# A change to a kernel

A Trainium2 kernel in Tile. Each change is traced through the code before it is run; then its result is given, and at the end why.

## The inputs

From the reference program:

~~~python
D_MODEL = 1024
BATCH = 1
SEQ = 512
DEPTH = 2
N_A_LAYERS = DEPTH // 2
N_B_LAYERS = DEPTH - N_A_LAYERS
EPS = 1e-6
GDN_HEADS = 6
GDN_DK = 128
GDN_DV = 128
GDN_QK_W = GDN_HEADS * GDN_DK
GDN_V_W = GDN_HEADS * GDN_DV
CONV_K = 4
CHUNK = 64
SWA_HEADS = 12
SWA_KV_HEADS = 2
SWA_DH = 64
SWA_GROUP = SWA_HEADS // SWA_KV_HEADS
SWA_Q_W = SWA_HEADS * SWA_DH
KV_W = SWA_KV_HEADS * SWA_DH
WINDOW = 128
SWA_BLOCK = 128
ROPE_THETA = 500000.0
ROT_DIM = SWA_DH // 4
MEM_LEN = 256
MEM_HEADS = 4
MEM_DH = 64
MEM_W = MEM_HEADS * MEM_DH
D_MIX = GDN_V_W + MEM_W
GDN_IN = 2 * GDN_QK_W + 2 * GDN_V_W + 2 * GDN_HEADS + MEM_W
SWA_IN = SWA_Q_W + MEM_W
D_FF = -(-8 * D_MODEL // (3 * 256)) * 256
kernel_name = "yoco_gdn_swa_sink_memory_trunk"
_drawn_inputs = setup_inputs
def setup_inputs(seed: int = 0) -> dict:
    key = jax.random.key(seed)
    ks = jax.random.split(key, 24)
    f32 = jnp.float32
    def dense(k, shape, fan_in):
        return jax.random.normal(k, shape, f32) * (fan_in ** -0.5)
    def gain(k, shape):
        return 1.0 + 0.02 * jax.random.normal(k, shape, f32)
    x = jax.random.normal(ks[0], (BATCH, SEQ, D_MODEL), f32)
    mem = jax.random.normal(ks[1], (BATCH, MEM_LEN, D_MODEL), f32)
    positions = (jnp.arange(SEQ, dtype=jnp.int32)[None, :]
                 + jax.random.randint(ks[2], (BATCH, 1), 0, 4096, dtype=jnp.int32))
    dt0 = jnp.exp(jax.random.uniform(ks[15], (N_A_LAYERS, GDN_HEADS), f32,
                                     math.log(1e-3), math.log(1e-1)))
    return {
        "x": x,
        "mem": mem,
        "positions": positions,
        "ln_mix": gain(ks[3], (DEPTH, D_MODEL)),
        "ln_ffn": gain(ks[4], (DEPTH, D_MODEL)),
        "ln_mem": gain(ks[5], (D_MODEL,)),
        "w_mem_kv": dense(ks[6], (DEPTH, D_MODEL, 2 * MEM_W), D_MODEL),
        "w_out": dense(ks[7], (DEPTH, D_MIX, D_MODEL), D_MIX),
        "w_gate_up": dense(ks[8], (DEPTH, D_MODEL, 2 * D_FF), D_MODEL),
        "w_down": dense(ks[9], (DEPTH, D_FF, D_MODEL), D_FF),
        "gdn_w_in": dense(ks[10], (N_A_LAYERS, D_MODEL, GDN_IN), D_MODEL),
        "gdn_conv": dense(ks[11], (N_A_LAYERS, CONV_K, 2 * GDN_QK_W + GDN_V_W), CONV_K),
        "gdn_A_log": jnp.log(jax.random.uniform(ks[12], (N_A_LAYERS, GDN_HEADS), f32, 1.0, 16.0)),
        "gdn_dt_bias": dt0 + jnp.log(-jnp.expm1(-dt0)),
        "gdn_norm": gain(ks[13], (N_A_LAYERS, GDN_DV)),
        "swa_w_q": dense(ks[14], (N_B_LAYERS, D_MODEL, SWA_IN), D_MODEL),
        "swa_sinks": 0.5 * jax.random.normal(ks[16], (N_B_LAYERS, SWA_HEADS), f32),
        "ln_kv": gain(ks[17], (D_MODEL,)),
        "w_kv": dense(ks[18], (D_MODEL, 2 * KV_W), D_MODEL),
        "ln_final": gain(ks[19], (D_MODEL,)),
    }
def setup_inputs(seed=0):
    import zlib
    import numpy as np
    out = dict(_drawn_inputs(seed))
    spreads = {}
    factors = {'ln_mix': 3.149,
     'ln_ffn': 2.978,
     'ln_mem': 8.0,
     'gdn_norm': 4.822,
     'swa_sinks': 47.444,
     'ln_kv': 8.0,
     'ln_final': 7.98}
    for name, (base, spread) in spreads.items():
        noise = np.random.default_rng([zlib.crc32(name.encode()), seed]).standard_normal(out[name].shape)
        drawn = base * np.exp(spread * noise) if base else spread * noise
        out[name] = jnp.asarray(drawn.astype(out[name].dtype))
    for name, factor in factors.items():
        out[name] = (out[name] * factor).astype(out[name].dtype)
    return out
~~~

## The kernel

This version passes the check below. Parts that the changes do not touch are left out, as marked.

~~~python
import math
from contextlib import ExitStack, contextmanager
import numpy as np
import concourse.bass as bass
import concourse.tile as tile
from concourse import mybir
F32 = mybir.dt.float32
F32R = mybir.dt.float32r
I32 = mybir.dt.int32
AF = mybir.ActivationFunctionType
ALU = mybir.AluOpType
AX = mybir.AxisListType
PSUM = bass.MemoryType.PSUM
DRAM = bass.MemoryType.DRAM
P = 128
T = 512
D = 1024
KD = D // P
H = 6
NC = 4
NH = H * NC
ML = 256
DFF = 2816
FT = DFF // P
EPS = 1e-6
NEG = -1e30
BASE = 32
NB = P // BASE
LN_EXP = "natural_log_exp_and_others"
SILU_SIN = "silu_and_others"
G_MIX, G_FFN, G_MEM, G_KV, G_FIN = (0, 8), (16, 24), 32, 40, 48
G_CONV = 56
G_GDN = G_CONV + 18 * 4
G_N = G_GDN + 1
C_ID, C_U, C_ONE, C_CAUS, C_BAND = 0, 128, 256, 384, 512
C_SEL, C_INV, C_SIGN = 768, 780, 781
C_N = 782
INV_FREQ = [float.fromhex(s) for s in (
    "0x1.0000000000000p+0", "0x1.8d275e0000000p-3", "0x1.3411900000000p-5", "0x1.ddee9c0000000p-8",
    "0x1.72ba440000000p-10", "0x1.1f91f00000000p-12", "0x1.be21880000000p-15", "0x1.5a0f4e0000000p-17")]
SHUFFLE = list(range(8, 16)) + list(range(8)) + list(range(16, 32))
def _pieces(value, bits, n):
    out = []
    for _ in range(n - 1):
        q = 2.0 ** (math.floor(math.log2(abs(value))) - bits + 1)
        p = math.floor(value / q) * q
        out.append(p)
        value -= p
    out.append(float(np.float32(value)))
    return out
def constants():
# ... lines 52 to 57 left out
    c[:, C_BAND:C_BAND + P] = np.where(i[None, :] > i[:, None], 0.0, NEG)
    c[:, C_BAND + P:C_BAND + 2 * P] = np.where(i[None, :] <= i[:, None], 0.0, NEG)
    for e in range(12):
        c[e, C_SEL + e] = 1.0
        c[32 + e, C_SEL + e] = 1.0
    for p in range(P):
        if p % 64 < 16:
            c[p, C_INV] = INV_FREQ[p % 8]
            c[p, C_SIGN] = -1.0 if p % 64 < 8 else 1.0
    return c
class Builder:
    def __init__(self, tc, a):
        self.tc, self.nc, self.a = tc, tc.nc, a
        self.n = 0
        self.table, self.table_ins, self.table_users = None, None, []
    def t(self, pool, shape, dtype=F32, tag=None, bufs=None, name=None):
        self.n += 1
        nm = f"{name or tag}_{self.n}"
        kw = {}
        if tag is not None:
            kw["tag"] = tag
        if bufs is not None:
            kw["bufs"] = bufs
        return pool.tile(shape, dtype, name=nm, **kw)
    @contextmanager
    def banks(self, **bufs):
        with self.tc.tile_pool(name="ps", bufs=1, space=PSUM, reuse_waits="tile") as pool:
            self.pp, self.pbufs = pool, bufs
            yield
    def bank(self, tag, shape=(P, T)):
        return self.t(self.pp, list(shape), F32, tag, self.pbufs[tag])
    def nosync(self, ins, after):
        self.tc.add_manual_dep(
            ins, after.name,
            mybir.DependencyInfo(mybir.DependencyClass.NoSync, mybir.DependencyReason.DATA),
            reason="order of activations")
    def use(self, table):
        if self.table == table:
            return
        pre = self.nc.scalar.preload_act_table_set(table).ins
        if self.table_ins is not None:
            self.nosync(pre, self.table_ins)
        for u in self.table_users:
            self.nosync(pre, u)
        self.table, self.table_ins, self.table_users = table, pre, []
    def fn(self, out, in_, func, **kw):
        ins = self.nc.scalar.activation(out, in_, func, **kw).ins
        self.nosync(ins, self.table_ins)
        self.table_users.append(ins)
        return ins
    def copy(self, out, in_, **kw):
        self.copied = self.nc.scalar.activation(out, in_, AF.Copy, **kw).ins
    def square(self, out, in_):
        return self.nc.scalar.activation(out, in_, AF.Square).ins
    def mm(self, out, lhsT, rhs, start=True, stop=True):
        self.nc.tensor.matmul(out, lhsT, rhs, start=start, stop=stop)
    def tr(self, out, in_):
        k = in_.shape[0]
        self.nc.tensor.transpose(out, in_, self.ident[:k, :k])
    def tt(self, eng, out, a, b, op):
        return eng.tensor_tensor(out=out, in0=a, in1=b, op=op).ins
    def stt(self, out, in0, scalar, in1, op0, op1):
        self.nc.vector.scalar_tensor_tensor(out=out, in0=in0, scalar=scalar, in1=in1, op0=op0, op1=op1)
    def ts(self, out, in0, s1, op0, s2=None, op1=None):
        kw = {} if op1 is None else {"op1": op1}
        self.nc.vector.tensor_scalar(out=out, in0=in0, scalar1=s1, scalar2=s2, op0=op0, **kw)
    def pair(self, pool, tag=None, bufs=None):
        if tag is None:
            tag, bufs = "", KD
        return tuple(self.t(pool, [P, T], F32R, tag + p, bufs) for p in "hl")
    def split(self, src, hi, lo, eng=None):
        self.copy(hi, src)
        self.tt(eng or self.nc.vector, lo, src, hi.bitcast(F32), ALU.subtract)
    def split_gain(self, src, gain, hi, lo):
        self.copy(hi, src, scale=gain)
        self.stt(lo, src, gain, hi.bitcast(F32), ALU.mult, ALU.subtract)
    def load(self, src, pool=None, bufs=2):
        raw = self.t(pool or self.wpool, [P, D], F32, "wraw", bufs)[:, :src.shape[1]]
        self.nc.sync.dma_start(raw, src)
        return raw
    def weight(self, src, eng=None, raw=None, parts=1, pool=None):
        raw = self.load(src) if raw is None else raw
        n = raw.shape[1]
        hi = self.t(pool or self.wpool, [P, D], F32R, "whi", 3)[:, :n]
        lo = self.t(pool or self.wpool, [P, D], F32R, "wlo", 3)[:, :n]
        for i in range(parts):
            s = slice(i * n // parts, (i + 1) * n // parts)
            self.split(raw[:, s], hi[:, s], lo[:, s], eng or self.weng)
        return hi, lo
    def mm3(self, ps, w, k, act, start, stop):
        (wh, wl), (ah, al) = w, act
        s = slice(k * P, (k + 1) * P)
        self.mm(ps, wh[:, s], ah, start, False)
        self.mm(ps, wh[:, s], al, False, False)
        self.mm(ps, wl[:, s], ah, False, stop)
    def project(self, src, acts, tag="pj", order=range(KD)):
        w = self.weight(src)
        ps = self.bank(tag)
        for n, k in enumerate(order):
            self.mm3(ps, w, k, acts[k], n == 0, n == KD - 1)
        return ps
    def rsqrt(self, out, in_, mean, eps=None):
        self.fn(out, in_, AF.Ln, scale=1.0 / mean, bias=self.eps if eps is None else eps)
        self.fn(out, out, AF.Exp, scale=-0.5)
    def rstd_of(self, tiles, pool, out, eng=None, after=None):
        acc = None
        for x in tiles:
            sq = self.t(pool, [P, x.shape[1]], F32, "sq", 4)
            ins = self.square(sq, x)
            if after is not None:
                self.nosync(ins, after)
            if acc is None:
                acc = sq
            else:
                nxt = self.t(pool, [P, x.shape[1]], F32, "sqa", 2)
                self.tt(eng or self.nc.vector, nxt, acc, sq, ALU.add)
                acc = nxt
        ps = self.bank("g")[:, :x.shape[1]]
        self.mm(ps, self.ones, acc)
        self.rsqrt(out, ps, D)
        return acc
    def build(self):
        tc, nc, a = self.tc, self.nc, self.a
        with ExitStack() as st:
            opened = lambda name, **kw: tc.tile_pool(name=name, bufs=1, reuse_waits="tile", **kw)
            pool = lambda name, **kw: st.enter_context(opened(name, **kw))
            cp = pool("const")
            self.wpool, self.apool = pool("w"), pool("acta")
            self.dpool = pool("scratch", space=DRAM)
            self.load_constants(cp)
            self.weng = nc.vector
            with opened("layer0", side="right") as self.mpool:
                with self.banks(pj=3, g=2, sc=3):
                    with opened("early", side="right") as ep:
                        self.mem_and_norm(ep)
                        self.gates(ep)
                    with opened("gdn", side="right") as gp:
                        mix = self.gdn(gp)
                    self.bpool, xp = pool("actb"), pool("x")
                    self.x = [self.t(xp, [P, T], F32, f"x{k}") for k in range(KD)]
                    for k in range(KD):
                        nc.sync.dma_start(self.x[k], a["xT"][:, k, :])
                    self.rstd, self.cosT, self.sinT = (self.t(xp, [P, T], F32, n) for n in ("rstd", "cosT", "sinT"))
                    h = self.output(xp, 0, mix, self.bpool)
                with opened("ffn0", side="right") as fp, self.banks(pj=4, g=4):
                    self.ffn(fp, xp, 0, h, self.apool, rope=True)
            with self.banks(pj=2, g=2, pt=2, sc=2):
                with opened("swa", side="right") as sp:
                    mix = self.swa(sp)
                h = self.output(xp, 1, mix, self.apool)
            with opened("ffn1", side="right") as fp, self.banks(pj=4, g=4):
                self.ffn(fp, xp, 1, h, self.bpool)
    def load_constants(self, cp):
        nc, a = self.nc, self.a
        c = self.t(cp, [P, C_N], F32, "consts")
        g = self.t(cp, [P, G_N], F32, "gains")
        s = self.t(cp, [P, 24], F32, "small")
        nc.sync.dma_start(g, a["gains"])
        self.consts, self.gains, self.small = c, g, s
        self.ident = c[:, C_ID:C_ID + P]
        self.U = c[:, C_U:C_U + P]
# ... lines 219 to 226 left out
    def fetch_constants(self):
        self.nc.sync.dma_start(self.consts, self.a["consts"])
        self.nc.sync.dma_start(self.small, self.a["small"].partition_broadcast(P))
    def gain(self, base, k):
        return self.gains[:, base + k:base + k + 1]
    def mem_and_norm(self, ep):
# ... lines 233 to 237 left out
        self.use(LN_EXP)
        early = lambda src: self.load(src, ep, 6)
        raw = [self.t(ep, [P, D], F32, "wraw", 6)]
        for k in range(0, KD, 2):
            nc.sync.dma_start(mem[:, k:k + 2, :], a["memT"][:, k:k + 2, :])
            if k < 4:
                s = slice(k // 2 * T, (k // 2 + 1) * T)
                nc.sync.dma_start(raw[0][:, s], a["wmk"][0, 0][:, s])
        raw += [early(s) for s in (a["wmk"][0, 1], a["wmv"][0, 0], a["wmv"][0, 1])]
        self.fetch_constants()
        for k in range(KD):
            self.split_gain(mem[:, k, :], self.gain(G_MEM, k), mh[:, k, :], ml[:, k, :])
        raw += [early(s) for s in (a["wmk"][1, 0], a["wmk"][1, 1])]
        nc.sync.dma_start(x[:, 0:2, :], a["xT"][:, 0:2, :])
        raw += [early(s) for s in (a["wmv"][1, 0], a["wmv"][1, 1])]
        for k in range(2, KD, 2):
            nc.sync.dma_start(x[:, k:k + 2, :], a["xT"][:, k:k + 2, :])
        self.kept = {}
        mr = self.t(ep, [P, ML], F32, "mr")
        mc = self.t(ep, [P, 2], F32, "mc")
        xr = self.xr = self.t(self.mpool, [P, T], F32, "xr")
        mem_stats = lambda after: self.memory_stats(ep, mem, mr, mc, after)
        def keys(layer):
            ps, ks = [], []
            for m in range(2):
                w = self.weight(None, nc.vector, raw[4 * layer + m], 1 if m + layer else 2)
                ps.append(self.bank("pj")[:, :ML])
                for k in range(KD):
                    self.mm3(ps[m], w, k, (mh[:, k, :], ml[:, k, :]), k == 0, k == KD - 1)
            if layer == 0:
                mem_stats(self.copied)
            for m in range(2):
                kt = self.t(ep, [P, ML], F32, "kt", 2)
                self.tt(nc.vector, kt, ps[m], mr, ALU.mult)
                hl = self.keep(kt, layer, "mk", m, ep)
                if layer == 0:
                    ks.append(self.stack_keys(self.mpool, *hl, f"ms{m}"))
            return ks
        def values(layer):
            vs = []
            w = [self.weight(None, nc.vector, raw[4 * layer + 2 + j]) for j in range(2)]
            for j in range(2):
                ps = self.bank("pj")[:, :ML]
                s = slice(j * P, (j + 1) * P)
                for k in range(KD):
                    wh, wl = w[k // 4]
                    c = slice((k % 4) * ML, (k % 4 + 1) * ML)
                    self.mm(ps, mh[:, k, s], wh[:, c], k == 0, False)
                    self.mm(ps, ml[:, k, s], wh[:, c], False, False)
                    self.mm(ps, mh[:, k, s], wl[:, c], False, k == KD - 1)
                vt = self.t(ep, [P, ML], F32, "kt", 2)
                self.copy(vt, ps, scale=mc[:, j:j + 1])
                vs.append(self.keep(vt, layer, "mv", j, self.mpool))
            return vs
        def norm():
            self.h = []
            for k in range(KD):
                self.h.append(self.pair(self.apool))
                self.split_gain(x[:, k, :], self.gain(G_MIX[0], k), *self.h[k])
# ... lines 297 to 308 left out
    def memory_stats(self, ep, mem, mr, mc, after):
        acc = self.rstd_of([mem[:, k, :] for k in range(KD)], ep, mr, after=after)
        pc = self.bank("g")
        for j in range(2):
            self.mm(pc[:, j:j + 1], acc[:, j * P:(j + 1) * P], self.one)
        self.rsqrt(mc, pc[:, 0:2], D)
    def keep(self, src, layer, name, m, pool):
        if layer == 0:
            hl = [self.t(pool, [P, ML], F32R, f"{name}{m}{p}") for p in "hl"]
            self.split(src, *hl)
            return hl
        if m == 0:
            self.kept[name] = self.t(self.dpool, [P, 2, ML], F32, name)
        self.nc.sync.dma_start(self.kept[name][:, m, :], src)
    def fetch(self, sp, name, tag):
        src = self.t(sp, [P, 2 * ML], F32, tag, 2)
        self.nc.sync.dma_start(src, self.kept[name].rearrange("p m i -> p (m i)"))
        hl = [self.t(sp, [P, 2 * ML], F32R, name + p) for p in "hl"]
        self.split(src, *hl)
        return hl
# ... lines 329 to 331 left out
        ps = self.bank("pj")[:64, :]
# ... lines 333 to 377 left out
    def normed(self, m):
        ps = self.project(self.a["win"][m], self.h)
        self.tt(self.nc.vector, ps, ps, self.xr, ALU.mult)
        return ps
    def conv_tile(self, m, out):
        ps = self.normed(m)
        tap = lambda j: self.gains[:, G_CONV + 4 * m + j:G_CONV + 4 * m + j + 1]
        self.copy(out, ps, scale=tap(3))
        for j in (2, 1, 0):
            s = 3 - j
            self.stt(out[:, s:], ps[:, :T - s], tap(j), out[:, s:], ALU.mult, ALU.add)
        return out
    def gdn(self, gp):
# ... lines 391 to 398 left out
        DT = [self.t(gp, [P, NC, P], F32, f"DT{h}") for h in range(H)]
# ... lines 400 to 404 left out
        N = [every[:, h * NC:(h + 1) * NC, :] for h in range(H)]
# ... lines 406 to 476 left out
        AT = DT
# ... lines 478 to 489 left out
        S = [None] * H
# ... lines 491 to 521 left out
    def base_inverse(self, gp, base_in):
# ... lines 523 to 527 left out
        L = big(0)
        nc.sync.dma_start(L.rearrange("p a b -> p (a b)"), base_in.rearrange("n b e -> (n b) e"))
        X = big(1)
# ... lines 531 to 542 left out
        for nm, src in (("basex", X), ("basext", Xt)):
# ... lines 544 to 558 left out
    def solve(self, gp, h, N, X64, Tt):
        X = X64[:, h * NC:(h + 1) * NC, :]
        B = BASE
        part = lambda ps, a, w: ps[:, a * w * NC:(a + 1) * w * NC].rearrange("p (c m) -> p c m", c=NC)
        ps = self.bank("sc")
# ... lines 564 to 577 left out
        ps = self.bank("sc")
        B = 2 * BASE
# ... lines 580 to 588 left out
    def scan_step(self, gp, h, c, S, kn, Tt, kg, vt, qg, AT, br):
# ... lines 590 to 592 left out
        ps = self.bank("sc", [P, 4, P])
        if S is None:
            R = vt[:, c, :]
        else:
            self.mm(ps[:, 0, :], kn[:, s], S)
            R = self.t(gp, [P, P], F32, "R", 3)
# ... lines 599 to 615 left out
    def stack_queries(self, pool, hi, lo, tags=("qs0", "qs1")):
        out = [self.t(pool, [P, T], F32R, t, 3) for t in tags]
        for b in range(2):
            r = slice(64 * b, 64 * b + 64)
            o = slice(64 - 64 * b, 128 - 64 * b)
            self.nc.sync.dma_start(out[b][r].bitcast(F32), hi[r].bitcast(F32))
            self.nc.sync.dma_start(out[b][o].bitcast(F32), lo[r].bitcast(F32))
        return out
# ... lines 624 to 636 left out
    def attention(self, pool, q, kk, vv, m, out, sinks=None):
        nc = self.nc
        win = sinks is not None
        bufs = 2 if "pt" in self.pbufs else 1
# ... lines 641 to 645 left out
        for n0 in range(0, NC, 2):
            for b in range(2):
# ... lines 648 to 656 left out
                if win:
                    for n in (n0, n0 + 1):
                        c0 = 0 if n else P
                        nc.vector.tensor_tensor_reduce(
                            out=sm[n][:, b, c0:], in0=ps[:, n - n0, c0:], in1=self.band[:, c0:], scale=1.0,
                            scalar=NEG, op0=ALU.add, op1=ALU.max, accum_out=mx[:, b * NC + n:b * NC + n + 1])
                else:
                    nc.vector.tensor_reduce(out=mx[:, i:i + 2], in_=ps, op=ALU.max, axis=AX.X)
                    self.ts(nm[:, i:i + 2], mx[:, i:i + 2], -0.125, ALU.mult)
# ... lines 666 to 669 left out
        if win:
            sk = sinks.unsqueeze(2).to_broadcast([P, 2, NC])
            v4 = lambda ap: ap.rearrange("p (b n) -> p b n", b=2)
            self.stt(v4(mx), v4(mx), 0.125, sk, ALU.mult, ALU.max)
            self.ts(nm, mx, -1.0, ALU.mult)
            es = self.t(pool, [P, 2 * NC], F32, "es", 2)
            self.tt(nc.vector, v4(es), v4(nm), sk, ALU.add)
            self.fn(es, es, AF.Exp)
            for n in range(NC):
                c0 = 0 if n else P
                for b in range(2):
                    i = b * NC + n
                    self.fn(sm[n][:, b, c0:], sm[n][:, b, c0:], AF.Exp, scale=0.125, bias=nm[:, i:i + 1],
                            accum_out=den[:, i:i + 1])
            self.tt(nc.vector, den, den, es, ALU.add)
        nc.vector.reciprocal(den, den)
        po = []
        for n in range(NC):
            if n % 2 == 0:
                po.append(self.bank("sc"))
            c0 = P if win and n == 0 else 0
            w = 2 * P - c0
            p = sm[n][:, :, c0:]
            dn = den.rearrange("p (b n) -> p n b", b=2)[:, n, :]
            if n % 2:
                for b in range(2):
                    self.copy(p[:, b], p[:, b], scale=dn[:, b:b + 1])
            else:
                for b in range(2):
                    self.ts(p[:, b], p[:, b], dn[:, b:b + 1], ALU.mult)
            pt = self.bank("pt" if "pt" in self.pbufs else "g", [P, 2, 2, P])
            k0 = c0 // P
            for j in range(k0, 2):
                for b in range(2):
                    self.tr(pt[:, j, b, :], sm[n][:, b, j * P:(j + 1) * P])
            th = self.t(pool, [P, 2, 2, P], F32R, "pth", bufs)
            tl = self.t(pool, [P, 2, 2, P], F32R, "ptl", bufs)
            self.copy(th[:, k0:], pt[:, k0:])
            self.tt(nc.vector, tl[:, k0:], pt[:, k0:], th[:, k0:].bitcast(F32), ALU.subtract)
            o = po[n // 2][:, (n % 2) * 2 * P:(n % 2 + 1) * 2 * P]
            for j in range(k0, 2):
                if win:
                    vh, vl = (x[:, n - 1 + j, :] for x in vv)
                else:
                    vh, vl = (x[:, m * P:(m + 1) * P] for x in vv[j])
                fh = th[:, j].rearrange("p b q -> p (b q)")
                fl = tl[:, j].rearrange("p b q -> p (b q)")
                self.mm(o, vh, fh, j == k0, False)
                self.mm(o, vh, fl, False, False)
                self.mm(o, vl, fh, False, j == 1)
        oh, ol = out
        for half in range(2):
            for b in range(2):
                r = slice(64 * b, 64 * b + 64)
                src = po[half][r].rearrange("p (n b q) -> p n b q", n=2, b=2)[:, :, b, :]
                c = slice(half * 2 * P, (half + 1) * 2 * P)
                hi = oh[r, c].rearrange("p (n q) -> p n q", n=2)
                self.copy(hi, src)
                self.tt(nc.vector, ol[r, c].rearrange("p (n q) -> p n q", n=2), src, hi.bitcast(F32), ALU.subtract)
    def output(self, xp, layer, mix, hpool):
        nc, a = self.nc, self.a
        self.weng = nc.vector
        h = []
        self.acc = None
        for m in range(KD):
            ps = self.project(a["wout"][layer, m], mix, ("pj", "pj", "g", "g")[m % 4],
                              (6, 7, 0, 1, 2, 3, 4, 5))
            self.tt(nc.vector, self.x[m], ps, self.x[m], ALU.add)
            hl = self.pair(hpool)
            self.split_gain(self.x[m], self.gain(G_FFN[layer], m), *hl)
            h.append(hl)
            self.acc = self.accumulate(xp, self.acc, self.x[m], m)
        return h
    def ffn(self, fp, xp, layer, h, apool, rope=False):
        nc, a = self.nc, self.a
        acc = self.acc
        half = FT // 2
        for f0 in (0, half):
            acts = []
            for f in range(f0, f0 + half):
                pg = self.project(a["wgu"][layer, 2 * f], h, "pj")
                pu = self.project(a["wgu"][layer, 2 * f + 1], h, "g")
                if f == 0:
                    self.rstd_from(acc)
                    self.use(SILU_SIN)
                g = self.t(fp, [P, T], F32, "fg", 2)
                self.tt(nc.vector, g, pg, self.rstd, ALU.mult)
                self.fn(g, g, AF.Silu)
                self.tt(nc.gpsimd, g, g, self.rstd, ALU.mult)
                u = self.t(fp, [P, T], F32, "fu", 2)
                self.tt(nc.vector, u, pu, g, ALU.mult)
                hl = self.pair(apool) if f - f0 < KD else self.pair(fp, f"ac{f - f0}")
                self.split(u, *hl)
                acts.append(hl)
                if rope and f == 4:
                    self.rope_tables(fp)
            self.acc = None
            tail = KD - 1 if f0 and layer else KD
            down = lambda m, j, n, **kw: self.weight(a["wdn"][layer, m][:, (f0 + j) * P:(f0 + j + n) * P], **kw)
            for m in range(tail):
                ps = self.bank("pj")
                for j, n in ((0, 6), (6, 5)):
                    w = down(m, j, n)
                    for k in range(n):
                        self.mm3(ps, w, k, acts[j + k], j + k == 0, j + k == half - 1)
                self.tt(nc.vector, self.x[m], ps, self.x[m], ALU.add)
                if f0:
                    self.acc = self.accumulate(xp, self.acc, self.x[m], m)
        if tail < KD:
            w = {m: [down(m, j, n, pool=fp if m == KD - 1 and tail < KD - 1 else None) for j, n in ((0, 6), (6, 5))] for m in range(tail, KD)}
            for t in (slice(0, T // 2), slice(T // 2, T)):
                acc = self.acc[:, t]
                for m in range(tail, KD):
                    ps = self.bank("pj")[:, :T // 2]
                    for k in range(half):
                        self.mm3(ps, w[m][k // 6], k % 6, [x[:, t] for x in acts[k]], k == 0, k == half - 1)
                    x = self.x[m][:, t]
                    self.tt(nc.vector, x, ps, x, ALU.add)
                    self.accumulate(xp, acc, x, m, acc)
                self.final(fp, acc, t)
    def rstd_from(self, acc, t=slice(0, T)):
        self.use(LN_EXP)
        ps = self.bank("g")[:, t]
        self.mm(ps, self.ones, acc)
        self.rsqrt(self.rstd[:, t], ps, D)
    def accumulate(self, pool, acc, x, m, out=None):
        n = x.shape[1]
        sq = self.t(pool, [P, T], F32, "sq", 2)[:, :n]
        self.square(sq, x)
        if acc is None:
            return sq
        nxt = self.t(pool, [P, T], F32, "sqa", 2) if out is None else out
        self.tt(self.nc.vector, nxt, acc, sq, ALU.add)
        return nxt
    def rope_tables(self, pool):
        nc, a = self.nc, self.a
        pi = self.t(pool, [P, T], I32, "rpi")
        nc.sync.dma_start(pi, a["positions"].partition_broadcast(P))
        r = self.t(pool, [P, T], F32, "rr")
        n = self.t(pool, [P, T], F32, "rn")
        nc.vector.tensor_copy(r, pi)
        self.ts(r, r, self.consts[:, C_INV:C_INV + 1], ALU.mult)
        magic = 1.5 * 2.0 ** 23
        for turn in (2 * math.pi * 4096, 2 * math.pi):
            self.ts(n, r, float(np.float32(1.0 / turn)), ALU.mult, magic, ALU.add)
            self.ts(n, n, -magic, ALU.add)
            for part in _pieces(turn, 7, 5):
                self.stt(r, n, -part, r, ALU.mult, ALU.add)
        self.ts(r, r, math.pi * (1 - 1e-7), ALU.min, -math.pi * (1 - 1e-7), ALU.max)
        sn = self.t(pool, [P, T], F32, "rsn")
        self.fn(sn, r, AF.Sin)
        self.ts(self.sinT, sn, self.consts[:, C_SIGN:C_SIGN + 1], ALU.mult)
        self.ts(r, r, math.pi / 2, ALU.add)
        self.ts(n, r, math.pi, ALU.is_gt, -2 * math.pi, ALU.mult)
        self.tt(nc.vector, r, r, n, ALU.add)
        self.ts(r, r, math.pi * (1 - 1e-7), ALU.min, -math.pi * (1 - 1e-7), ALU.max)
        self.fn(self.cosT, r, AF.Sin)
    def rope(self, pool, ps, hi, lo):
        nc = self.nc
        q = self.t(pool, [P, T], F32, "rq", 2)
        s = self.t(pool, [P, T], F32, "rs", 2)
        nc.vector.stream_shuffle(s, ps, SHUFFLE)
        self.tt(nc.vector, q, ps, self.cosT, ALU.mult)
        self.tt(nc.vector, s, s, self.sinT, ALU.mult)
        self.tt(nc.vector, q, q, s, ALU.add)
        self.split(q, hi, lo)
    def swa(self, sp):
        nc, a = self.nc, self.a
        part = lambda t, m: t[:, m * ML:(m + 1) * ML]
        memK = self.stack_keys(sp, *self.fetch(sp, "mk", "rq"), "ms")
        memK = [[[part(t, m) for t in two] for two in memK] for m in range(2)]
        memV = self.fetch(sp, "mv", "rs")
        memV = [[part(t, m) for t in memV] for m in range(2)]
        hk, h, qs, mix = [], [], {}, {}
        for t, base, pool in ((h, G_MIX[1], self.apool), (hk, G_KV, self.bpool)):
            for k in range(KD):
                t.append(self.pair(pool))
                self.split_gain(self.x[k], self.gain(base, k), *t[k])
        sinks = self.small[:, 12:24].rearrange("p (b t) -> p t b", b=2)
        kk, vv = [], []
        def queries(t):
            ps = self.project(a["wq"][t], h)
            if len(qs) == 0:
                self.rstd_from(self.acc)
                for table in (self.cosT, self.sinT):
                    self.tt(nc.vector, table, table, self.rstd, ALU.mult)
            q = self.pair(sp, "q", 1)
            if t < 6:
                self.rope(sp, ps, *q)
            else:
                n = self.t(sp, [P, T], F32, "rq", 2)
                self.tt(nc.vector, n, ps, self.rstd, ALU.mult)
                self.split(n, *q)
            qs[t] = self.stack_queries(sp, *q)
        def keys():
            k = self.pair(sp, "q", 1)
            self.rope(sp, self.project(a["wkv"][0], hk), *k)
            kk.extend(self.stack_keys(sp, *k, "ks"))
        def values():
            ps = self.project(a["wkv"][1], hk)
            v = self.t(sp, [P, T], F32, "rs", 2)
            self.tt(nc.vector, v, ps, self.rstd, ALU.mult)
            vv.append(v)
        def transpose_values():
            v = vv.pop()
            pt = self.bank("g")
            for c in range(NC):
                self.tr(pt[:, c * P:(c + 1) * P], v[:, c * P:(c + 1) * P])
            hl = [self.t(sp, [P, NC, P], F32R, n) for n in ("vh", "vl")]
            flat = lambda ap: ap.rearrange("p c i -> p (c i)")
            self.copy(flat(hl[0]), pt)
            self.tt(nc.vector, flat(hl[1]), pt, flat(hl[0]).bitcast(F32), ALU.subtract)
            vv.extend(hl)
        def attend(t):
            mix[t] = self.pair(self.bpool)
            if t < 6:
                self.attention(sp, qs[t], kk, vv, t, mix[t], sinks[:, t, :])
            else:
                self.attention(sp, qs[t], memK[t - 6], memV, t - 6, mix[t])
        queries(6)
# ... lines 890 to 892 left out
        attend(6)
        transpose_values()
        queries(0)
        attend(7)
        for t in range(6):
            if t < 5:
                queries(t + 1)
            attend(t)
        return [mix[t] for t in range(KD)]
    def final(self, fp, acc, t):
        nc = self.nc
        self.rstd_from(acc, t)
        r = self.rstd[:, t]
        rows = self.a["out"].rearrange("(k p) t -> p k t", p=P)
        for k0 in range(0, KD, 2):
            o = self.t(fp, [P, 2, T // 2], F32, f"fin{k0}", 2)
            for k in (k0, k0 + 1):
                x, y = self.x[k][:, t], o[:, k - k0, :]
                if k0 == 4:
                    self.copy(y, x, scale=self.gain(G_FIN, k))
                    self.tt(nc.gpsimd, y, y, r, ALU.mult)
                else:
                    self.stt(y, x, self.gain(G_FIN, k), r, ALU.mult, ALU.mult)
            nc.sync.dma_start(rows[:, k0:k0 + 2, t], o)
def layout(i):
    f = lambda n: np.ascontiguousarray(i[n])
    cols = lambda v: v.reshape(-1, P).T
    def tiles(w, order=None):
        k, m = w.shape
        t = w.reshape(k // P, P, m // P, P).transpose(2, 1, 0, 3).reshape(m // P, P, k)
        return np.ascontiguousarray(t if order is None else t[order])
    x, mem = f("x")[0], f("mem")[0]
    rows = lambda v: np.ascontiguousarray(v.T.reshape(KD, P, -1).transpose(1, 0, 2))
    mix, ffn = f("ln_mix"), f("ln_ffn")
    conv = f("gdn_conv")[0].reshape(4, 18, P).transpose(2, 1, 0).reshape(P, 72)
    gains = np.concatenate(
        [cols(mix[0]), cols(mix[1]), cols(ffn[0]), cols(ffn[1]), cols(f("ln_mem")), cols(f("ln_kv")),
         cols(f("ln_final")), conv, f("gdn_norm")[0][:, None]], axis=1)
    win = f("gdn_w_in")[0]
# ... lines 932 to 938 left out
    gu = f("w_gate_up")
    pair = [j for t in range(FT) for j in (t, FT + t)]
    return {
        "xT": rows(x), "memT": rows(mem), "positions": f("positions"), "gains": np.ascontiguousarray(gains),
# ... lines 943 to 947 left out
        "wout": np.stack([tiles(wo[0]), tiles(o1)]),
        "wgu": np.stack([tiles(w, pair) for w in gu]),
        "wdn": np.stack([tiles(w) for w in f("w_down")]),
        "wkv": tiles(f("w_kv")),
        "wq": tiles(np.concatenate([q, wq[:, 768:]], axis=1)),
        "consts": constants(),
    }
def kernel(**inputs):
    import concourse.bacc as bacc
    from concourse.bass_utils import run_bass_kernel_spmd
    arrays = layout({k: np.asarray(v) for k, v in inputs.items()})
    nc = bacc.Bacc("TRN2", target_bir_lowering=False, num_devices=1)
    aps = {n: nc.dram_tensor(f"in_{n}", v.shape, mybir.dt.from_np(v.dtype), kind="ExternalInput").ap()
           for n, v in arrays.items()}
    aps["out"] = nc.dram_tensor("out_0_dram", (D, T), F32, kind="ExternalOutput").ap()
    with tile.TileContext(nc) as tc:
        Builder(tc, aps).build()
    r = run_bass_kernel_spmd(nc, [{f"in_{n}": v for n, v in arrays.items()}], core_ids=[0])
    return np.ascontiguousarray(r.results[0]["out_0_dram"].T).reshape(1, T, D)
~~~

## The check

Each version is built for the chip and then run in the instruction-level simulator with its race detector on. The run must end, and the outputs must be finite and agree with the reference within bounds. A version can fail by a data race, a semaphore race, a deadlock, NaN or inf, wrong values, a read of memory that it has not written, or a refusal by the build. The simulator fills memory that was never written with NaN and refuses most reads of bytes that still belong to an earlier tile. Tile gives a tile its slot at its first write; tiles of one tag take their slots in the order in which the code first writes them, while other ready work may be reordered; a deadlock over slots is found when the kernel is built.

## Change 1, to the kernel above

~~~diff
--- before.py
+++ after.py
@@ -70,6 +70,7 @@
         self.tc, self.nc, self.a = tc, tc.nc, a
         self.n = 0
         self.table, self.table_ins, self.table_users = None, None, []
+        self.odd = None
     def t(self, pool, shape, dtype=F32, tag=None, bufs=None, name=None):
         self.n += 1
         nm = f"{name or tag}_{self.n}"
@@ -131,9 +132,10 @@
     def split_gain(self, src, gain, hi, lo):
         self.copy(hi, src, scale=gain)
         self.stt(lo, src, gain, hi.bitcast(F32), ALU.mult, ALU.subtract)
-    def load(self, src, pool=None, bufs=2):
-        raw = self.t(pool or self.wpool, [P, D], F32, "wraw", bufs)[:, :src.shape[1]]
-        self.nc.sync.dma_start(raw, src)
+    def load(self, src, pool=None, bufs=2, n=None):
+        raw = self.t(pool or self.wpool, [P, D], F32, "wraw", bufs)[:, :n or src.shape[1]]
+        if src is not None:
+            self.nc.sync.dma_start(raw, src)
         return raw
     def weight(self, src, eng=None, raw=None, parts=1, pool=None):
         raw = self.load(src) if raw is None else raw
@@ -199,8 +201,8 @@
                         nc.sync.dma_start(self.x[k], a["xT"][:, k, :])
                     self.rstd, self.cosT, self.sinT = (self.t(xp, [P, T], F32, n) for n in ("rstd", "cosT", "sinT"))
                     h = self.output(xp, 0, mix, self.bpool)
-                with opened("ffn0", side="right") as fp, self.banks(pj=4, g=4):
-                    self.ffn(fp, xp, 0, h, self.apool, rope=True)
+            with opened("ffn0", side="right") as fp, self.banks(pj=4, g=4):
+                self.ffn(fp, xp, 0, h, self.apool, rope=True)
             with self.banks(pj=2, g=2, pt=2, sc=2):
                 with opened("swa", side="right") as sp:
                     mix = self.swa(sp)
@@ -743,10 +745,18 @@
     def ffn(self, fp, xp, layer, h, apool, rope=False):
         nc, a = self.nc, self.a
         acc = self.acc
-        half = FT // 2
-        for f0 in (0, half):
-            acts = []
-            for f in range(f0, f0 + half):
+        for f0, f1 in ((0, 12), (12, FT)):
+            last = bool(f0 and layer)
+            acts, u, slots = [], [], []
+            def store():
+                if not slots:
+                    n = self.used
+                    self.used += 1
+                    slots.append(self.pair(apool) if n < KD else self.pair(fp, f"ac{n - KD}"))
+                return slots.pop()
+            self.used = 0
+            quarter = None
+            for f in range(f0, f1):
                 pg = self.project(a["wgu"][layer, 2 * f], h, "pj")
                 pu = self.project(a["wgu"][layer, 2 * f + 1], h, "g")
                 if f == 0:
@@ -756,37 +766,114 @@
                 self.tt(nc.vector, g, pg, self.rstd, ALU.mult)
                 self.fn(g, g, AF.Silu)
                 self.tt(nc.gpsimd, g, g, self.rstd, ALU.mult)
-                u = self.t(fp, [P, T], F32, "fu", 2)
-                self.tt(nc.vector, u, pu, g, ALU.mult)
-                hl = self.pair(apool) if f - f0 < KD else self.pair(fp, f"ac{f - f0}")
-                self.split(u, *hl)
-                acts.append(hl)
+                u.append(self.t(fp, [P, T], F32, "fu", 3))
+                self.tt(nc.vector, u[-1], pu, g, ALU.mult)
+                if len(u) == 2:
+                    acts.append(self.quarters(fp, u, store, last))
+                    u = []
                 if rope and f == 4:
                     self.rope_tables(fp)
             self.acc = None
-            tail = KD - 1 if f0 and layer else KD
-            down = lambda m, j, n, **kw: self.weight(a["wdn"][layer, m][:, (f0 + j) * P:(f0 + j + n) * P], **kw)
-            for m in range(tail):
-                ps = self.bank("pj")
-                for j, n in ((0, 6), (6, 5)):
-                    w = down(m, j, n)
-                    for k in range(n):
-                        self.mm3(ps, w, k, acts[j + k], j + k == 0, j + k == half - 1)
-                self.tt(nc.vector, self.x[m], ps, self.x[m], ALU.add)
-                if f0:
-                    self.acc = self.accumulate(xp, self.acc, self.x[m], m)
-        if tail < KD:
-            w = {m: [down(m, j, n, pool=fp if m == KD - 1 and tail < KD - 1 else None) for j, n in ((0, 6), (6, 5))] for m in range(tail, KD)}
+            tail = KD - 2 if last else KD
+            for m in range(0, tail, 2):
+                self.down(fp, layer, m, f0, f1, acts)
+                for i in (m, m + 1):
+                    if f0:
+                        self.acc = self.accumulate(xp, self.acc, self.x[i], i)
+        if last:
+            n = f1 - f0
+            pieces = [(0, n // 2), (n // 2, n)]
+            w = {m: [self.weight(a["wdn"][layer, m][:, (f0 + i) * P:(f0 + j) * P]) for i, j in pieces] for m in (KD - 2, )}
+            plain = [acts[k // 2]["full"][k % 2] for k in range(n)]
+            ps = self.bank("pj")
+            for k in range(n):
+                self.mm3(ps, w[KD - 2][k // (n // 2)], k % (n // 2), plain[k], k == 0, k == n - 1)
+            self.tt(nc.vector, self.x[KD - 2], ps, self.x[KD - 2], ALU.add)
+            self.acc = self.accumulate(xp, self.acc, self.x[KD - 2], KD - 2)
+            m = KD - 1
+            w = [self.weight(a["wdn"][layer, m][:, (f0 + i) * P:(f0 + j) * P]) for i, j in pieces]
             for t in (slice(0, T // 2), slice(T // 2, T)):
                 acc = self.acc[:, t]
-                for m in range(tail, KD):
-                    ps = self.bank("pj")[:, :T // 2]
-                    for k in range(half):
-                        self.mm3(ps, w[m][k // 6], k % 6, [x[:, t] for x in acts[k]], k == 0, k == half - 1)
-                    x = self.x[m][:, t]
-                    self.tt(nc.vector, x, ps, x, ALU.add)
-                    self.accumulate(xp, acc, x, m, acc)
+                ps = self.bank("pj")[:, :T // 2]
+                for k in range(n):
+                    self.mm3(ps, w[k // (n // 2)], k % (n // 2), [x[:, t] for x in plain[k]], k == 0, k == n - 1)
+                x = self.x[m][:, t]
+                self.tt(nc.vector, x, ps, x, ALU.add)
+                self.accumulate(xp, acc, x, m, acc)
                 self.final(fp, acc, t)
+    def quarters(self, fp, u, store, full):
+        nc = self.nc
+        q = T // 2
+        b11, b12, b21, b22 = u[0][:, :q], u[0][:, q:], u[1][:, :q], u[1][:, q:]
+        two = [self.t(fp, [P, 6 * P], F32, "wsum", 3)[:, :T] for _ in range(2)]
+        t = [x[:, i * q:(i + 1) * q] for x in two for i in range(2)]
+        sub = lambda o, x, y: self.tt(nc.vector, o, x, y, ALU.subtract)
+        sub(t[0], b12, b11)
+        sub(t[1], b22, t[0])
+        sub(t[2], b22, b12)
+        sub(t[3], b21, t[1])
+        out = {}
+        if full or self.odd is None:
+            first = store()
+        else:
+            first = self.odd
+        if full:
+            self.split(u[0], *first)
+            r = slice(0, q)
+        else:
+            r = slice(0, q) if self.odd is None else slice(q, T)
+            self.odd = first if self.odd is None else None
+            self.split(b11, *[x[:, r] for x in first])
+        out[11] = [x[:, r] for x in first]
+        second = store()
+        self.split(u[1], *second)
+        out[21], out[22] = ([x[:, i * q:(i + 1) * q] for x in second] for i in range(2))
+        out["full"] = (first, second)
+        for i in (0, 2):
+            hl = store()
+            self.split(two[i // 2], *hl)
+            out[f"t{i + 1}"], out[f"t{i + 2}"] = ([x[:, j * q:(j + 1) * q] for x in hl] for j in range(2))
+        return out
+    def down(self, fp, layer, m, f0, f1, acts):
+        nc, a = self.nc, self.a
+        n = len(acts)
+        q = T // 2
+        src = lambda i, j: a["wdn"][layer, m + i].rearrange("p (k c) -> p k c", c=P)[:, f0 + j:f1:2, :]
+        def load(i, j):
+            raw = self.load(None, n=n * P) if j else self.t(fp, [P, 6 * P], F32, "wquad", 2)[:, :n * P]
+            nc.sync.dma_start(raw.rearrange("p (k c) -> p k c", c=P), src(i, j))
+            return raw
+        a11, a21, a22, a12 = load(0, 0), load(1, 0), load(1, 1), load(0, 1)
+        def sum(x, y, op):
+            o = self.t(fp, [P, 6 * P], F32, "wsum", 3)[:, :n * P]
+            self.tt(nc.vector, o, x, y, op)
+            return o
+        def product(ps, w, b, start, stop):
+            hl = self.weight(None, raw=w)
+            for k in range(n):
+                self.mm3(ps, hl, k, acts[k][b], start and k == 0, stop and k == n - 1)
+        def add(i, half, ps):
+            x = self.x[m + i][:, half * q:(half + 1) * q]
+            self.tt(nc.vector, x, ps, x, ALU.add)
+        pa, pd, pc = (self.bank(t)[:, :q] for t in ("pj", "pj", "g"))
+        product(pa, a11, 11, True, True)
+        add(0, 0, pa)
+        s1 = sum(a21, a22, ALU.add)
+        product(pd, s1, "t1", True, True)
+        add(1, 1, pd)
+        s2 = sum(s1, a11, ALU.subtract)
+        product(pa, s2, "t2", False, True)
+        add(0, 1, pa)
+        s3 = sum(a11, a21, ALU.subtract)
+        product(pa, s3, "t3", False, True)
+        add(1, 1, pa)
+        product(pc, a12, 21, True, True)
+        add(0, 0, pc)
+        s4 = sum(a12, s2, ALU.subtract)
+        product(pd, s4, 22, False, True)
+        add(0, 1, pd)
+        product(pa, a22, "t4", False, True)
+        add(1, 0, pa)
     def rstd_from(self, acc, t=slice(0, T)):
         self.use(LN_EXP)
         ps = self.bank("g")[:, t]
@@ -803,10 +890,10 @@
         return nxt
     def rope_tables(self, pool):
         nc, a = self.nc, self.a
-        pi = self.t(pool, [P, T], I32, "rpi")
+        pi = self.t(pool, [P, 6 * P], F32, "wquad", 2)[:, :T].bitcast(I32)
         nc.sync.dma_start(pi, a["positions"].partition_broadcast(P))
-        r = self.t(pool, [P, T], F32, "rr")
-        n = self.t(pool, [P, T], F32, "rn")
+        r = self.t(pool, [P, 6 * P], F32, "wsum", 3)[:, :T]
+        n = self.t(pool, [P, 6 * P], F32, "wsum", 3)[:, :T]
         nc.vector.tensor_copy(r, pi)
         self.ts(r, r, self.consts[:, C_INV:C_INV + 1], ALU.mult)
         magic = 1.5 * 2.0 ** 23
@@ -816,7 +903,7 @@
             for part in _pieces(turn, 7, 5):
                 self.stt(r, n, -part, r, ALU.mult, ALU.add)
         self.ts(r, r, math.pi * (1 - 1e-7), ALU.min, -math.pi * (1 - 1e-7), ALU.max)
-        sn = self.t(pool, [P, T], F32, "rsn")
+        sn = self.t(pool, [P, 6 * P], F32, "wquad", 2)[:, :T]
         self.fn(sn, r, AF.Sin)
         self.ts(self.sinT, sn, self.consts[:, C_SIGN:C_SIGN + 1], ALU.mult)
         self.ts(r, r, math.pi / 2, ALU.add)
@@ -905,7 +992,11 @@
         r = self.rstd[:, t]
         rows = self.a["out"].rearrange("(k p) t -> p k t", p=P)
         for k0 in range(0, KD, 2):
-            o = self.t(fp, [P, 2, T // 2], F32, f"fin{k0}", 2)
+            if k0 < 4:
+                o = self.t(fp, [P, T], F32, ("fg", "fu")[k0 // 2], 2 + k0 // 2)
+            else:
+                o = self.t(fp, [P, 6 * P], F32, "wsum", 3)[:, :T]
+            o = o.rearrange("p (k t) -> p k t", k=2)
             for k in (k0, k0 + 1):
                 x, y = self.x[k][:, t], o[:, k - k0, :]
                 if k0 == 4:
~~~

### Trace

1. Hunks in order.
   - `__init__`: new state `self.odd`.
   - `load`: argument `n`, and `src` may be None (tag `wraw`).
   - `build`: `ffn0` leaves the `layer0` block.
   - `ffn`: splits 12 + 10, pairs of tiles, `store()` over `apool` and `ac*`, a new tail for m = 6, 7.
   - `quarters`: tags `wsum` and `fu`, halves of T.
   - `down`: seven products in `pa`, `pd`, `pc` (two `pj` banks, one `g`).
   - `rope_tables`: scratch moves to `wquad`/`wsum`.
   - `final`: output tiles move to `fg`, `fu`, `wsum`.

2. `load`. `[:, :n or src.shape[1]]` with n = 768 or 640 never evaluates `src.shape`. With n None, `src` is always given. `weight(None, raw=w)` takes the width from `raw`. Old callers are unchanged.

3. Weight views. `src(i, j)` takes `f0 + j:f1:2`. For (0, 12) this gives k tiles 0,2,..,10 or 1,3,..,11, six each. For (12, 22) it gives 12,14,..,20 or 13,..,21, five each. `acts` has 6 and 5 entries, and the widths 768 and 640 fit [P, 768] and [P, 1024].

4. Algebra. `quarters` forms T1 = b12-b11, T2 = b22-T1, T3 = b22-b12, and T4 = b21-T2. `down` forms S1 = a21+a22, S2 = S1-a11, S3 = a11-a21, S4 = a12-S2. Then:
   - x[m] left gets a11·b11 + a12·b21, which is right.
   - x[m] right gets (a11·b11 + S2·T2) + (S1·T1 + S4·b22), the Winograd C12.
   - x[m+1] right gets S1·T1 + (a11·b11 + S2·T2 + S3·T3), which is C22.
   - x[m+1] left gets U3 + a22·(b21-T2), which is C21.
   
   The keys match: `two[0]` holds t1, t2 and `two[1]` holds t3, t4.

5. PSUM. Could resuming `pa` with `start=False` after a read lose the sum? The Trainium skill's PSUM page states that the last-matmul flag has no effect and that a matmul without the first flag adds where the bit is set. `pa` and `pd` each own a bank, so no other `start` clears their bits. VectorE reads leave the bits alone, and Tile orders each `add` against the next matmul. This closes.

6. Slots in `down`. `wquad` 2: a11, a21. `wraw` 2: a22, a12. `wsum` 3: s1, s2, s3, then s4 reuses the slot of s1, whose readers (its split and the sum s2) precede s4. The next pair's loads wait for readers already issued. No cycle arises here. `fu` has 3 slots with at most two live plus the next. `wsum` in `quarters` holds two, both read by splits in the same call.

7. Rope and final. At f = 4, `u` holds one tile. Rope takes wquad, wsum, wsum, wquad, and these are read only inside `rope_tables`. `bitcast(I32)` keeps 4 bytes. In `final`, k0 = 0 gives `fg` with 2, k0 = 2 gives `fu` with 3, and k0 = 4, 6 give `wsum`; counts agree with the other users of those tags.

8. Tail. For layer 1, f0 = 12: n = 10, pieces (0,5), (5,10). `k // 5` selects the piece and `k % 5` the block. `acts[k // 2]["full"][k % 2]` is the full tile, valid because `full` splits all of `u[0]`. m = 0, 2, 4 go through `down`, and 6 and 7 go plainly.

9. Store counts. When not full, a pair that opens an odd slot calls `store()` four times, and one that fills it calls three times. First block: 4+3+4+3+4+3 = 21, so n = 0..20, giving eight `apool` pairs and ac0..ac12. The full block: 5·4 = 20.

10. Space during `ffn0`/`ffn1`, bytes per partition:
    - constants about 3136+544+96 = 3776, plus what the omitted lines add
    - w: 8192+12288+12288 = 32768
    - acta and actb: 32768 each
    - x: 16384+6144+4096+4096 = 30720
    - fp: fg 4096, fu 6144, wsum 9216, wquad 6144, ac 13·4096 = 53248, together 78848
    
    The total is 211648. The limit is 208 KiB = 212992, leaving 1344. It fits unless omitted constant tiles exceed that. Moving `ffn0` out of `layer0` is what makes room for it.

11. Lifetime of `self.odd`. It is set to None only in `__init__`. `ffn` resets `self.used` and an unused `quarter`, but not `self.odd`. Trips, layer 0:
    - f0 = 0, pair 0: None, so `first = store()`, r = left, odd = first. Pair 1: r = right, odd = None. After six pairs it is None.
    - f0 = 12, `last = bool(12 and 0)` = False, so the non-full path is used. Five pairs: set, clear, set, clear, set. It ends holding the `first` of pair 4.

12. Which tile is that? Stores in this block: pair 0 takes n = 0..3, pair 1 4..6, pair 2 7..10, pair 3 11..13, pair 4 starts at n = 14. `self.pair(fp, f"ac{14 - 8}")` is the `ac6` pair in pool `ffn0`. That pool closes with its `with`, before `swa` opens.

13. Next use. Layer 1, f0 = 0: `last` is False and `if full or self.odd is None` is false, so `first = self.odd`. Then `r = slice(q, T)` and `self.split(b11, *[x[:, r] for x in first])` writes the right half of `ffn0`'s `ac6`, and `out[11]` is read by `product(pa, a11, 11, ...)` in every `down` of that block. Could a reset intervene? None appears between the two `ffn` calls, nor in the printed part of `swa`.

14. Consequence. Tile's release of a tile depends on all its accessors. The accessors of this `ac6` now include layer 1's split and the matmuls of `down`. Pools `swa` and `ffn1` open on the same right side over `ffn0`'s bytes. `ffn1` alone needs 78848 of about 80 KiB there, so its tiles must lie over the old `ac6`, whichever order its tags take. Such a tile needs the old `ac6` released. That release waits for the layer-1 `down` matmuls. Those wait for all `ffn1` activation tiles of the block, one of which (or the scratch that makes them) sits on the held bytes. If a `swa` tile overlaps, the cycle is wider still: layer 1's `b11` depends on the output of `swa`. Either way no slot can be given.

15. If the builder instead fixed the release at pool exit without later accessors, the same bytes would be overwritten by `ffn1` tiles before `down` reads them, and the result would be an earlier-tile access or wrong values. Neither route gives a pass.

16. Weighing. The algebra, banks, slots and space close. The stale `self.odd`, left by an odd count of five pairs in layer 0, is certain on every schedule. The forecast is a failure at build time through a slot cycle over the closed pool's `ac6`, with a stale-tile access as the second possibility.

Verdict before the run: it deadlocks (chance of passing: 5 in 100).

### Result

The version deadlocked.

~~~text
DeadlockException: Deadlock detected!
Tile pj_1245_6581 (needed by I-6582, InstMatmult from kernel.py::114) is waiting for a slot of tag 'pj' of pool 'ps' (bufs=2); all of that tag's slots are held by pj_1224_6486, pj_1234_6536.
Tile whi_1321_6961 (needed by I-6963, InstActivation from kernel.py::110) is waiting for a slot of tag 'whi' of pool 'w' (bufs=3); all of that tag's slots are held by whi_1243_6577, whi_1253_6628, whi_1286_6792.
Tile wraw_1392_7299 (needed by I-7300, InstDMACopy from kernel.py::138) is waiting for a slot of tag 'wraw' of pool 'w' (bufs=2); all of that tag's slots are held by wraw_1320_6959, wraw_1356_7129.
If the tiles on a line above must be live at the same time, raise bufs= for their tag or give some of them another tag.
  line 1054, in kernel: with tile.TileContext(nc) as tc:
~~~

## Trying a fix

Steps 11 to 14 found this fault: `self.odd` keeps `ffn0`'s `ac6` pair into layer 1. The message shows step 14's wider branch: `pj` with bufs=2 is the bank set around `swa`, so `pj_1245_6581`, `whi_1321_6961` and `wraw_1392_7299` are queued behind it.

~~~diff
--- before.py
+++ after.py
@@ -756,5 +756,5 @@
                 return slots.pop()
             self.used = 0
-            quarter = None
+            self.odd = None
             for f in range(f0, f1):
                 pg = self.project(a["wgu"][layer, 2 * f], h, "pj")
~~~

Each block now starts with no open half, so layer 1's first pair calls `store()` and nothing touches `ffn0` after its pool closes. Layer 1's first block still stores 4+3+4+3+4+3 = 21 pairs, up to `ac12`, so no tag or byte is added. The unpaired half in layer 0 is simply never read. The remaining risks are the narrow space total with left-out constants and a value fault the deadlock hid; the recounted products show none. Chance of passing: 91 in 100.

The patched version stopped with an error in the simulator.

~~~text
RuntimeError: I-4277: start=False matmul into pj_822_4220 outside an open accumulation group in that PSUM bank (none started, already stopped, or the data belongs to another group): missing start=True?
~~~

### A second try, on top of the first

The first fault is gone: the build completes, and one it hid now shows. The message names I-4277, a `start=False` matmul into `pj_822_4220`, in a bank with no open group. Only `down` does this: `product(pa, a11, 11, True, True)` ends its group at `k == n - 1`, then `product(pa, s2, "t2", False, True)` resumes it. The `s3` and `a22` calls on `pa` and `s4` on `pd` repeat the slip. Step 5 argued from the written bits, but the check also requires an open group. A repair must give each product its own group. Leaving groups open would have VectorE read unfinished ones between products. Restarting each group and adding every product to each half that contains it needs no such read.

~~~diff
--- before.py
+++ after.py
@@ -859,19 +859,26 @@
         product(pa, a11, 11, True, True)
         add(0, 0, pa)
+        add(0, 1, pa)
+        add(1, 0, pa)
+        add(1, 1, pa)
         s1 = sum(a21, a22, ALU.add)
         product(pd, s1, "t1", True, True)
+        add(0, 1, pd)
         add(1, 1, pd)
         s2 = sum(s1, a11, ALU.subtract)
-        product(pa, s2, "t2", False, True)
+        product(pa, s2, "t2", True, True)
         add(0, 1, pa)
+        add(1, 0, pa)
+        add(1, 1, pa)
         s3 = sum(a11, a21, ALU.subtract)
-        product(pa, s3, "t3", False, True)
+        product(pa, s3, "t3", True, True)
+        add(1, 0, pa)
         add(1, 1, pa)
         product(pc, a12, 21, True, True)
         add(0, 0, pc)
         s4 = sum(a12, s2, ALU.subtract)
-        product(pd, s4, 22, False, True)
+        product(pd, s4, 22, True, True)
         add(0, 1, pd)
-        product(pa, a22, "t4", False, True)
+        product(pa, a22, "t4", True, True)
         add(1, 0, pa)
     def rstd_from(self, acc, t=slice(0, T)):
~~~

All seven products now open and close their own group, so no `start=False` matmul follows a stop. The adds grow from 7 to 14, and each half of `x` still receives its sum from step 4: two, four, four and four products. Tile holds each restart of `pa` or `pd` until the earlier adds have read it. No tile or bank is added. Rounding order changes slightly; a value fault not yet reached remains the chief risk. Chance of passing: 88 in 100.

The patched version passed the check.

The run confirms the two patches together: the check passes; the patched version was not run on a chip. The reset cures the first fault; the restarts cure the second for the check. Given up is resuming sums in `pa` and `pd`, so 14 adds replace 7, while the seven products stay. "A repair must give each product its own group" is too strong.

## Why change 1 failed

By the Tile rule that a tile's release depends on all its accessors, a use traced after a pool has closed still holds that pool's bytes. Before the change the tile was chosen by `f - f0` and held in the local `acts`, so no tile of `acts` passed from one `ffn` call to the next.

The second fault has its own rule: for matmuls issued as `mm` issues them, with `start` and `stop` alone, the check accepts a `start=False` matmul only while its accumulation group is open, and `stop=True` closes it. The Trainium skill's PSUM page says that the stop flag has no observable effect on hardware and that the written bits stay set, so there the resumed matmuls would add as step 5 says. Only the checker objects to them. Before the change each printed sum ended once, after its last product, and was read only then.

On a chip. The build stops while the instructions are being ordered, so no program exists and nothing reaches a chip.

The trace in hindsight. Steps 11 to 14 decided it: the five-pair parity, the leftover pair, its reuse in layer 1 and the release that cannot come. Step 11's "It is set to None only in `__init__`" is false as worded: `quarters` also clears it when a second half is taken. What was missing is a reset between blocks. Step 9's counts of 21 and 20 stores hold.

Step 14 left open whether a `swa` tile overlaps; the stall during the `bufs=2` banks fits that wider cycle, but the message names neither `ac6` nor a `swa` tile, so "The message shows" in the first try is too strong. Step 15's alternative did not occur.

Step 5's "This closes" holds for the written bits but not for the check, which refused the resumed groups once the deadlock was gone; step 16 repeats the slip in saying that the banks close. Step 10 rests on left-out constant lines, and the passing run bears out that the tiles fit.

To carry over. When a change stores a half-used tile on the object to pair it with a later call, count the calls per block for odd parity and check that the reference is cleared before any call after the tile's pool has closed can use it, since a later access holds the closed pool's bytes. When a sum in PSUM is resumed by matmuls issued with `start` and `stop` alone, also check that no earlier `stop` has closed its group, since the check refuses that even where the written bits would add.
